# A change to a kernel

A Trainium2 kernel in Tile for eight cores. Each change is traced through the code before it is run; then its result is given, and at the end why.

## The inputs

From the reference program:

~~~python
D_MODEL = 2048
BATCH = 1
SEQ = 256
DEPTH = 2
CHUNK = 64
QBLOCK = 128
N_MIXERS = 2
N_SB_LAYERS = (DEPTH + 1) // 2
N_ML_LAYERS = DEPTH // 2
EPS = 1e-6
SB_HEADS = 16
SB_HEAD_DIM = D_MODEL // SB_HEADS
SB_WIDTH = SB_HEADS * SB_HEAD_DIM
ML_HEADS = 8
ML_QK_DIM = (D_MODEL // 2) // ML_HEADS
ML_V_DIM = D_MODEL // ML_HEADS
ML_QK_WIDTH = ML_HEADS * ML_QK_DIM
ML_V_WIDTH = ML_HEADS * ML_V_DIM
ML_IN_WIDTH = 2 * ML_QK_WIDTH + 2 * ML_V_WIDTH + 2 * ML_HEADS
N_GROUPS = 4
EXPERTS_PER_GROUP = 8
N_EXPERTS = N_GROUPS * EXPERTS_PER_GROUP
TOP_K = 2
EXPERT_FF = D_MODEL // 8
kernel_name = "hybrid_stickbreaking_mlstm_hmoe"
_drawn_inputs = setup_float32
def setup_float32(seed: int = 0) -> dict:
    key = jax.random.key(0)
    ks = jax.random.split(key, 20)
    f32 = jnp.float32
    nrm = lambda k, shape, scale: jax.random.normal(k, shape, f32) * scale
    x = nrm(ks[0], (BATCH, SEQ, D_MODEL), 1.0)
    norm_mix = 1.0 + nrm(ks[1], (DEPTH, D_MODEL), 0.01)
    norm_ffn = 1.0 + nrm(ks[2], (DEPTH, D_MODEL), 0.01)
    norm_final = 1.0 + nrm(ks[3], (D_MODEL,), 0.01)
    sb_w_in = nrm(ks[4], (N_SB_LAYERS, D_MODEL, 3 * SB_WIDTH), D_MODEL ** -0.5)
    sb_w_out = nrm(ks[5], (N_SB_LAYERS, SB_WIDTH, D_MODEL), SB_WIDTH ** -0.5)
    ml_w_in = nrm(ks[6], (N_ML_LAYERS, D_MODEL, ML_IN_WIDTH), D_MODEL ** -0.5)
    ml_b_i = nrm(ks[7], (N_ML_LAYERS, ML_HEADS), 0.1)
    ml_b_f = jnp.linspace(3.0, 6.0, ML_HEADS, dtype=f32)[None, :] + nrm(ks[8], (N_ML_LAYERS, ML_HEADS), 0.1)
    ml_g_head = 1.0 + nrm(ks[9], (N_ML_LAYERS, ML_V_WIDTH), 0.01)
    ml_w_out = nrm(ks[10], (N_ML_LAYERS, ML_V_WIDTH, D_MODEL), ML_V_WIDTH ** -0.5)
    moe_w_group = nrm(ks[11], (DEPTH, D_MODEL, N_GROUPS), D_MODEL ** -0.5)
    moe_b_group = nrm(ks[12], (DEPTH, N_GROUPS), 0.01)
    moe_w_expert = nrm(ks[13], (DEPTH, D_MODEL, N_EXPERTS), D_MODEL ** -0.5)
    moe_b_expert = nrm(ks[14], (DEPTH, N_EXPERTS), 0.01)
    moe_w1 = nrm(ks[15], (DEPTH, N_EXPERTS, D_MODEL, EXPERT_FF), D_MODEL ** -0.5)
    moe_w3 = nrm(ks[16], (DEPTH, N_EXPERTS, D_MODEL, EXPERT_FF), D_MODEL ** -0.5)
    moe_w2 = nrm(ks[17], (DEPTH, N_EXPERTS, EXPERT_FF, D_MODEL), EXPERT_FF ** -0.5)
    return {"x": x, "norm_mix": norm_mix, "norm_ffn": norm_ffn, "norm_final": norm_final,
            "sb_w_in": sb_w_in, "sb_w_out": sb_w_out,
            "ml_w_in": ml_w_in, "ml_b_i": ml_b_i, "ml_b_f": ml_b_f, "ml_g_head": ml_g_head,
            "ml_w_out": ml_w_out,
            "moe_w_group": moe_w_group, "moe_b_group": moe_b_group,
            "moe_w_expert": moe_w_expert, "moe_b_expert": moe_b_expert,
            "moe_w1": moe_w1, "moe_w3": moe_w3, "moe_w2": moe_w2}
def setup_float32(seed=0):
    import zlib
    import numpy as np
    out = dict(_drawn_inputs(seed))
    spreads = {}
    factors = {'norm_final': 34.599,
     'ml_b_i': 64.0,
     'ml_g_head': 13.208,
     'moe_b_group': 2.768,
     'moe_b_expert': 2.706}
    for name, (base, spread) in spreads.items():
        noise = np.random.default_rng([zlib.crc32(name.encode()), seed]).standard_normal(out[name].shape)
        drawn = base * np.exp(spread * noise) if base else spread * noise
        out[name] = __import__('jax').numpy.asarray(drawn.astype(out[name].dtype))
    for name, factor in factors.items():
        out[name] = (out[name] * factor).astype(out[name].dtype)
    return out
def setup_inputs():
    return {k: jnp.asarray(v).astype(jnp.bfloat16) for k, v in setup_float32(0).items()}
~~~

## The kernel

This version passes the check below. Parts that the changes do not touch are left out, as marked.

~~~python
from concourse import mybir
import concourse.bass as bass
from concourse.libnrt import PhysicalAddress, get_dma_mask_from_physical
BF = mybir.dt.bfloat16
F32 = mybir.dt.float32
I32 = mybir.dt.int32
AF = mybir.ActivationFunctionType
ALU = mybir.AluOpType
AX = mybir.AxisListType
GROUPS = [list(range(8))]
EPS = 1e-6
D = 2048
INFLIGHT = 0.875
CAP = 32
def input_shard_spec():
    c = ("core_a", "core_b", "hbm")
    return {
        "sb_w_out": (None, None, c),
        "ml_w_out": (None, None, c),
        "moe_w1": (None, c, None, None),
        "moe_w3": (None, c, None, None),
        "moe_w2": (None, c, None, None),
        "moe_w_group": (None, c, None),
        "moe_w_expert": (None, c, None),
    }
def kernel(tc, ins, outs):
    nc = tc.nc
    with ExitStack() as es:
        es.enter_context(nc.allow_low_precision(reason="bf16 operands"))
        _body(tc, nc, ins, outs, es)
from contextlib import ExitStack
def _body(tc, nc, ins, outs, es):
# ... lines 33 to 35 left out
    tmp = es.enter_context(tc.sbuf_pool(name="tmp", bufs=1))
# ... lines 37 to 39 left out
    vpid = nc.vector.partition_id()
    def big(dt=F32):
        return pp.tile([128, 512 if dt == F32 else 1024], dt, name="big", tag="big")
    def small(dt=F32):
        return ps.tile([128, 512 if dt == F32 else 1024], dt, name="small", tag="small")
    def exchange(*items):
        with tc.collective(replica_groups=GROUPS, shared_outs=[i[0] for i in items], sems=len(items)) as cc:
            ns = [cc.remote_dma_broadcast_einops(o, i, remote_sem=r, sizes={"p": 16} if "h" in pat else None, **{kind: pat}) for (o, i, kind, pat), r in zip(items, cc.sems)]
            for it, r, n in zip(items, cc.sems, ns):
                cc.wait_inc(r, n, acquire=[it[0]])
    NOSYNC = mybir.DependencyInfo(mybir.DependencyClass.NoSync, mybir.DependencyReason.SCHED_ONLY)
    SYNC = mybir.DependencyInfo(mybir.DependencyClass.Sync, mybir.DependencyReason.DATA)
    LNEXP = "natural_log_exp_and_others"
    def lnexp_after(prev):
        p = nc.scalar.preload_act_table_set(LNEXP)
        if prev is not None:
            tc.add_manual_dep(p.ins, prev.ins.name, NOSYNC, reason="table order")
    chain = []
    def wdma(out, in_, mb=0.25, free=False):
# ... lines 59 to 63 left out
        for o, i in halves:
            d = nc.sync.dma_start(out=o, in_=i)
            left = (INFLIGHT if sum(c[1] for c in chain) > 6 else 1.0) - mb
            if not free:
                for p, pmb in reversed(chain):
                    left -= pmb
                    if left < -0.01:
                        tc.add_manual_dep(d.ins, p.ins.name, SYNC, reason="dma pacing")
                        break
            chain.append((d, mb))
    vec0 = consts.tile([32, 128], BF, name="vec0")
    nc.scalar.dma_start(out=vec0[:], in_=ins["norm_mix"].rearrange("l (j p) -> (l j) p", p=128))
    x_in = ins["x"][0]
    xn = act.tile([128, 2, D], BF, name="xn", tag="xn")
# ... lines 78 to 80 left out
    vecs = consts.tile([64, 128], BF, name="vecs")
# ... lines 82 to 84 left out
    xown = act.tile([128, 2, 256], BF, name="xown")
    wq = wp.tile([128, 16, 768], BF, name="wq", tag="wq")
    wqs = ins["sb_w_in"][0].rearrange("(j p) c -> p j c", p=128)
    for s in range(3):
        for h in range(2):
            wdma(wq[:, 8 * h : 8 * h + 8, 256 * s : 256 * s + 256], wqs[:, 8 * h : 8 * h + 8, bass.ds(spid * 256 + 2048 * s, 256)], 0.5, True)
    gfb = consts.tile([128, 256], BF, name="gfb")
    wo = []
    def load_wo(i):
        w = ins["sb_w_out" if i == 0 else "ml_w_out"][0].rearrange("(j p) c -> p j c", p=128)
        wo.append(wp.tile([128, 16, 256], BF, name=f"wo{i}", tag="wo"))
        for h in range(4):
            wdma(wo[i][:, 4 * h : 4 * h + 4, :], w[:, 4 * h : 4 * h + 4, :])
    def load_moe(l):
        w13 = [wp.tile([128, 4, 4, 512], BF, name=f"w13_{q}") for q in range(4)]
        w2 = [wp.tile([128, 8, 512], BF, name=f"w2_{q}") for q in range(4)]
        for q in range(4):
            for u, nm in enumerate(("moe_w1", "moe_w3")):
                for e in range(4):
                    wdma(
                        w13[q][:, e, :, 256 * u : 256 * u + 256],
                        ins[nm][l, e, 512 * q : 512 * q + 512, :].rearrange("(j p) f -> p j f", p=128),
                    )
        for e in range(4):
            for q in range(4):
                wdma(w2[q][:, 2 * e : 2 * e + 2, :], ins["moe_w2"][l, e, :, 512 * q : 512 * q + 512].rearrange("(a p) d -> p a d", p=128))
        return w13, w2
    wifb = consts.tile([128, 2, 16], BF, name="wifb")
    nc.sync.dma_start(out=wifb[:], in_=ins["ml_w_in"][0][bass.ds(spid * 256, 256), 6144:6160].rearrange("(a p) c -> p a c", p=128))
    row = consts.tile([1, 344], BF, name="row")
    nc.sync.dma_start(out=row[:, 88:344], in_=ins["norm_final"][bass.ds(spid * 256, 256)].rearrange("(o c) -> o c", o=1))
    load_wo(0)
    moe_w = load_moe(0)
    wm = wp.tile([128, 16, 768], BF, name="wm", tag="wq")
    wms = ins["ml_w_in"][0].rearrange("(j p) c -> p j c", p=128)
    for h in range(4):
        hs = slice(4 * h, 4 * h + 4)
        wdma(wm[:, hs, 0:256], wms[:, hs, bass.ds(spid * 128 + spid % 2 * 896, 256)])
    for u in range(2):
        for h in range(4):
            hs = slice(4 * h, 4 * h + 4)
            wdma(wm[:, hs, 256 + 256 * u : 512 + 256 * u], wms[:, hs, bass.ds(spid * 256 + 2048 + 2048 * u, 256)])
    lnexp_after(None)
    identf = consts.tile([128, 128], F32, name="identf")
    nc.gpsimd.memset(identf[:], 0.0)
    nc.gpsimd.affine_select(out=identf[:], in_=identf[:], pattern=[[-1, 128]], compare_op=ALU.not_equal, fill=1.0, base=0, channel_multiplier=1)
    ident = consts.tile([128, 128], BF, name="ident")
    nc.vector.tensor_copy(ident[:], identf[:])
    gT = consts.tile([128, 6, 16], F32, name="gT")
    onesb = consts.tile([128, 128], BF, name="onesb")
    nc.vector.memset(onesb[:], 1.0)
    mbias = consts.tile([128, 128], BF, name="mbias")
    nc.gpsimd.memset(mbias[:], 0.0)
    nc.gpsimd.affine_select(out=mbias[:], in_=mbias[:], pattern=[[1, 128]], compare_op=ALU.is_gt, fill=-1e30, base=0, channel_multiplier=-1)
    uincl = consts.tile([128, 128], F32, name="uincl")
    nc.gpsimd.memset(uincl[:], 1.0)
    nc.gpsimd.affine_select(out=uincl[:], in_=uincl[:], pattern=[[1, 128]], compare_op=ALU.is_ge, fill=0.0, base=0, channel_multiplier=-1)
    nrev = consts.tile([128, 128], F32, name="nrev")
    nc.gpsimd.memset(nrev[:], -1.0)
    nc.gpsimd.affine_select(out=nrev[:], in_=nrev[:], pattern=[[-1, 128]], compare_op=ALU.is_ge, fill=0.0, base=0, channel_multiplier=1)
    epsb = consts.tile([128, 1], F32, name="epsb")
    nc.vector.memset(epsb[:], EPS)
    onesf = consts.tile([128, 128], F32, name="onesf")
    nc.vector.memset(onesf[:], 1.0)
    nonesf = consts.tile([128, 128], F32, name="nonesf")
    nc.vector.memset(nonesf[:], -1.0)
    oneb = consts.tile([128, 1], BF, name="oneb")
    nc.vector.memset(oneb[:], 1.0)
    ustr = consts.tile([128, 128], BF, name="ustr")
    nc.gpsimd.memset(ustr[:], 1.0)
    nc.gpsimd.affine_select(out=ustr[:], in_=ustr[:], pattern=[[1, 128]], compare_op=ALU.is_gt, fill=0.0, base=0, channel_multiplier=-1)
    iota1 = consts.tile([128, 32], BF, name="iota1")
    nc.gpsimd.iota(iota1[:], pattern=[[1, 32]], base=1, channel_multiplier=0, allow_small_or_imprecise_dtypes=True)
    rep = consts.tile([32, 4, 8, 16], BF, name="rep")
    nc.gpsimd.memset(rep[:], 0.0)
    nc.gpsimd.affine_select(out=rep[:], in_=rep[:], pattern=[[-1, 4], [-4, 8], [0, 16]], compare_op=ALU.not_equal, fill=1.0, base=0, channel_multiplier=1)
    sl_i = consts.tile([128, 1], I32, name="sl_i")
    nc.gpsimd.iota(sl_i[:], pattern=[[0, 1]], base=0, channel_multiplier=1)
    nc.vector.tensor_single_scalar(sl_i[:], sl_i[:], 15, op=ALU.bitwise_and)
    sidl = consts.tile([128, 2], F32, name="sidl")
    for h in range(2):
        nc.vector.tensor_scalar(sidl[:, h : h + 1], sl_i[:], 1.0 + 16 * h, None, ALU.add)
    cbias = consts.tile([128, 128], BF, name="cbias")
    nc.gpsimd.memset(cbias[:], 0.0)
    nc.gpsimd.affine_select(out=cbias[:], in_=cbias[:], pattern=[[1, 128]], compare_op=ALU.is_ge, fill=1e30, base=0, channel_multiplier=-1)
    wrb = consts.tile([128, 2, 2, 36], BF, name="wrb")
# ... lines 171 to 178 left out
    rbb = consts.tile([128, 2, 36], BF, name="rbb")
    mlb = consts.tile([128, 2, 8], BF, name="mlb")
    def rstd_of(ssq, n, name):
        v = tmp.tile([128, 2], F32, name="rv")
        nc.scalar.activation(v[:], ssq, AF.Ln, scale=1.0 / n, bias=epsb[:])
        r = act.tile([128, 2], F32, name=name)
        nc.scalar.activation(r[:], v[:], AF.Exp, scale=-0.5)
        return r
    E = mybir.EngineType
    es.enter_context(tc.manual_schedule(engines={E.PE, E.DVE, E.Activation}))
    mm = lambda o, l, r, st=False: nc.tensor.matmul(o, lhsT=l, rhs=r, start=st, stop=True, skip_group_check=True)
    def warm(n, after=None):
        pt = small()
        for i in range(n):
            d = nc.tensor.matmul(pt[:].rearrange("p (a b) -> p a b", a=4), lhsT=ident[:], rhs=onesb[:].unsqueeze(1).to_broadcast([128, 4, 128]), start=True, stop=True)
            if after is not None and i == 0:
                tc.add_manual_dep(d.ins, after.ins.name, SYNC, reason="clock")
    def gains(dst, v, n):
        pt = small(BF)
        nc.tensor.transpose(pt[:, 0:n], v[:], ident[0:n, 0:n])
        nc.vector.tensor_copy(dst, pt[:, 0:n].rearrange("p (a b) -> p a b", b=16))
    warm(6)
    gains(gT[:, 0:2, :], vec0, 32)
    ssq0 = act.tile([128, 2, 2], F32, name="ssq0")
    junk = act.tile([128, 1024], BF, name="junk", tag="C")
    hT = act.tile([128, 16, 256], BF, name="hT")
    lo = act.tile([128, 16, 256], BF, name="lo", tag="lo")
    tps = []
    for q in range(4):
# ... lines 208 to 212 left out
        if q % 2 == 0:
            nc.vector.tensor_tensor(hT[:, 4 * q : 4 * q + 4, :], tp[:].rearrange("p (k t) -> p k t", k=4), gT[:, 0, 4 * q : 4 * q + 4].unsqueeze(2).to_broadcast([128, 4, 256]), ALU.mult)
        else:
            for k in range(4):
                nc.scalar.activation(hT[:, 4 * q + k, :], tp[:, 256 * k : 256 * k + 256], AF.Copy, scale=gT[:, 0, 4 * q + k : 4 * q + k + 1])
    for h in range(2):
        for a in range(2):
            nc.scalar.activation(junk[:], xn[:, a, 1024 * h : 1024 * h + 1024], AF.Square, accum_out=ssq0[:, a, h : h + 1])
    for j in range(16):
        nc.vector.scalar_tensor_tensor(lo[:, j, :], tps[j // 4][:, 256 * (j % 4) : 256 * (j % 4) + 256], gT[:, 0, j : j + 1], hT[:, j, :], ALU.mult, ALU.subtract)
    ss0 = act.tile([128, 2], F32, name="ss0")
    nc.vector.tensor_tensor(ss0[:], ssq0[:, :, 0], ssq0[:, :, 1], ALU.add)
    rs0 = rstd_of(ss0[:], D, "rs0")
    rB = act.tile([128, 1, 256], F32, name="rB", tag="pay")
    def proj_t(pt, s, half):
        for h in range(2):
            for j in range(8 * half, 8 * half + 8):
                nc.tensor.matmul(pt[:, 256 * h : 256 * h + 256], lhsT=wq[:, j, 256 * s + 128 * h : 256 * s + 128 * h + 128], rhs=hT[:, j, :], start=(j + h == 0), stop=(j == 15), skip_group_check=True)
    qT = act.tile([128, 2, 256], BF, name="qT")
    kT = act.tile([128, 2, 256], BF, name="kT")
# ... lines 233 to 239 left out
    for a in range(2):
        nc.tensor.matmul(prb[:, 128 * a : 128 * a + 128], lhsT=rs0[:, a : a + 1].to_broadcast([128, 128]), rhs=identf[:], start=True, stop=True)
    nc.scalar.activation(rB[:, 0, :], prb[:, 0:256], AF.Copy)
    rBb = rB[:].to_broadcast([128, 2, 256])
    for pt, dst, c in ((pq, qT, 128.0**-0.5), (pk, kT, 1.0)):
        nc.vector.scalar_tensor_tensor(dst[:], pt[:].rearrange("p (a b) -> p a b", a=2), c, rBb, ALU.mult, ALU.mult)
    vN = act.tile([128, 2, 256], F32, name="vN", tag="n2")
    pv0 = [big(), None]
    def proj_v0(a, u):
        for j in range(16):
            nc.tensor.matmul(pv0[a][:, 0:256], lhsT=(hT, lo)[u][:, j, 128 * a : 128 * a + 128], rhs=wq[:, j, 512:768], start=(u + j == 0), stop=(u + j == 16))
    proj_v0(0, 0)
    gains(gT[:, 2:6, :], vecs, 64)
# ... lines 253 to 262 left out
    for h in range(2):
        az = act.tile([128, 384], F32, name=f"az{h}", tag=("gB", "x2T")[h])
        nc.scalar.activation(az[:], zs[h][:, 0:384], AF.Abs)
        nc.scalar.activation(az[:], az[:], AF.Exp, scale=-1.0)
        nc.scalar.activation(az[:], az[:], AF.Ln, bias=1.0)
        sp = act.tile([128, 384], F32, name=f"sp{h}", tag=("xg", "r1")[h])
        nc.vector.scalar_tensor_tensor(sp[:], zs[h][:, 0:384], 0.0, az[:], ALU.max, ALU.add)
        sps.append(sp)
    nc.scalar.activation(vN[:, 0, :], pv0[0][:, 0:256], AF.Copy, scale=rs0[:, 0:1])
    gown = consts.tile([128, 6, 2], F32, name="gown")
    nc.vector.tensor_copy(gown[:], gT[:, :, bass.ds(vpid * 2, 2)])
    nc.vector.tensor_copy(xown[:], xn[:, :, bass.ds(vpid * 256, 256)])
    def suffix(h):
        z, sp = zs[h], sps[h]
        mm(z[:, 0:256], nrev[:], sp[:, 0:256])
        mm(z[:, 128:256], nonesf[:], sp[:, 256:384])
        mm(z[:, 256:384], nrev[:], sp[:, 256:384])
        A = act.tile([128, 384], F32, name=f"A{h}", tag=("gB", "x2T")[h])
        nc.scalar.activation(A[:], z[:, 0:384], AF.Exp)
        return A
    A = [suffix(0)]
    pv0[1] = big()
# ... lines 285 to 291 left out
    oT = act.tile([128, 2, 256], BF, name="oT")
# ... lines 293 to 301 left out
    mlbo = consts.tile([128, 2, 1], F32, name="mlbo")
    nc.vector.tensor_copy(mlbo[:], mlb[:, :, bass.ds(vpid, 1)])
    wr = consts.tile([128, 2, 2, 36], F32, name="wr")
    wif = consts.tile([128, 2, 16], F32, name="wif")
# ... lines 306 to 308 left out
        nc.gpsimd.tensor_scalar(wif[:, dt, :], wifb[:, dt, :], gown[:, 1, dt : dt + 1], None, ALU.mult)
    def out_proj(l, oT, px):
        gdiag = act.tile([128, 2, 128], F32, name="gdiag")
        for dt in range(2):
            nc.gpsimd.tensor_scalar(gdiag[:, dt, :], identf[:], gown[:, 2 + l, dt : dt + 1], None, ALU.mult)
        oall = act.tile([128, 2, 8, 256], BF, name="oall", tag="lo")
        exchange(*[(oall[:, h, :, 128 * a : 128 * a + 128], oT[:, h, 128 * a : 128 * a + 128], "repeat", "R p t -> S p R t") for h in range(2) for a in range(2)])
        warm(12)
        for h in range(2):
            for a in range(2):
                ts = slice(128 * a, 128 * a + 128)
                for dt in range(2):
                    for r in range(8):
                        mm(px[dt][:, ts], wo[l][:, 2 * r + h, 128 * dt : 128 * dt + 128], oall[:, h, r, ts])
        return gdiag
    def router(l, px, gdiag, xT):
        sq = act.tile([128, 2, 256], BF, name="sq")
        nc.vector.tensor_copy(xT[:, 0, :], px[0][:, 0:256])
        nc.vector.tensor_tensor(sq[:, 0, :], xT[:, 0, :], xT[:, 0, :], ALU.mult)
        nc.vector.tensor_copy(xT[:, 1, :], px[1][:, 0:256])
        nc.scalar.activation(sq[:, 1, :], px[1][:, 0:256], AF.Square)
        pst = small()
        pn = [big(), big()]
        for dt in range(2):
            for a in range(2):
                mm(pst[:, 37 * a : 37 * a + 36], xT[:, dt, 128 * a : 128 * a + 128], wr[:, l, dt, :], a + dt == 0)
        for dt in range(2):
            for a in range(2):
                mm(pst[:, 37 * a + 36 : 37 * a + 37], sq[:, dt, 128 * a : 128 * a + 128], oneb[:])
        payL = act.tile([128, 74], F32, name="payL")
        nc.vector.tensor_copy(payL[:], pst[:, 0:74])
        recL = act.tile([128, 8, 74], F32, name="recL")
        exchange((recL[:], payL[:], "repeat", "R p f -> S p R f"))
        for a in range(2):
            for dt in range(2):
                mm(pn[a][:, 128 * dt : 128 * dt + 128], xT[:, dt, 128 * a : 128 * a + 128], gdiag[:, dt, :], dt == 0)
        warm(5)
        ssm = act.tile([128, 2], F32, name="ssm")
        nc.vector.tensor_reduce(ssm[:], recL[:].rearrange("p r (a c) -> p a c r", a=2)[:, :, 36, :], AX.X, ALU.add)
        st = act.tile([128, 2, 37], F32, name="st")
        got = nc.vector.tensor_reduce(st[:].rearrange("p a b -> p (a b)"), recL[:].rearrange("p r c -> p c r"), AX.X, ALU.add)
        warm(6, got)
        rs = rstd_of(ssm[:], D, "rs_moe")
        pay = act.tile([128, 2, 256], BF, name="pay", tag="pay")
        for a in range(2):
            nc.scalar.activation(pay[:, a, :], pn[a][:, 0:256], AF.Copy, scale=rs[:, a : a + 1])
        lg = act.tile([128, 2, 36], F32, name="lg")
        for a in range(2):
            nc.vector.scalar_tensor_tensor(lg[:, a, :], st[:, a, 0:36], rs[:, a : a + 1], rbb[:, l, :], ALU.mult, ALU.add)
        gm = tmp.tile([128, 2, 1], F32, name="gm")
        nc.vector.tensor_reduce(gm[:], lg[:, :, 0:4], AX.X, ALU.max)
        msk = tmp.tile([128, 2, 4], F32, name="msk")
        nc.vector.tensor_tensor(msk[:], lg[:, :, 0:4], gm[:].to_broadcast([128, 2, 4]), ALU.is_lt)
        el = act.tile([128, 2, 32], F32, name="el")
        for a in range(2):
            nc.vector.scalar_tensor_tensor(
                el[:, a, :].rearrange("p (g e) -> p g e", g=4), msk[:, a, :].unsqueeze(2).to_broadcast([128, 4, 8]), -1e30,
                lg[:, a, 4:36].rearrange("p (g e) -> p g e", g=4), ALU.mult, ALU.add)
        m8 = tmp.tile([128, 2, 8], F32, name="m8")
        for a in range(2):
            nc.vector.max(m8[:, a, :], el[:, a, :])
        sel = act.tile([128, 2, 32], BF, name="sel")
        nc.vector.tensor_tensor(sel[:], el[:], m8[:, :, 1:2].to_broadcast([128, 2, 32]), ALU.is_ge)
        ppos = small()
        nc.tensor.matmul(ppos[:, 0:32], lhsT=ustr[:], rhs=sel[:, 0, :], start=True, stop=True)
        nc.tensor.matmul(ppos[:, 32:64], lhsT=ustr[:], rhs=sel[:, 1, :], start=True, stop=False)
        nc.tensor.matmul(ppos[:, 32:64], lhsT=onesb[:], rhs=sel[:, 0, :], start=False, stop=True)
        warm(1)
        pm1 = act.tile([128, 2, 32], BF, name="pm1")
        nc.vector.scalar_tensor_tensor(pm1[:], ppos[:, 0:64].rearrange("p (a e) -> p a e", a=2), 1.0, sel[:], ALU.add, ALU.mult)
        ptp = small(BF)
        for a in range(2):
            nc.tensor.transpose(ptp[0:32, 128 * a : 128 * a + 128], pm1[:, a, :], ident[:])
        pcnt = small()
        for a in range(2):
            nc.tensor.matmul(pcnt[0:1, 0:32], lhsT=oneb[:], rhs=sel[:, a, :], start=(a == 0), stop=(a == 1))
        pmT = act.tile([32, 256], BF, name="pmT")
        nc.scalar.activation(pmT[:], ptp[0:32, 0:256], AF.Copy)
        S = act.tile([128, 2, 32, 32], BF, name="S", tag="hT")
        for c, a in ((1, 1), (0, 0), (0, 1), (1, 0)):
            eng, op = (nc.gpsimd, ALU.subtract) if c * a else (nc.vector, ALU.is_equal)
            eng.tensor_tensor(S[:, a, 16 * c : 16 * c + 16], iota1[:].unsqueeze(1).to_broadcast([128, 16, 32]), pm1[:, a, 16 * c : 16 * c + 16].unsqueeze(2).to_broadcast([128, 16, 32]), op)
        nc.vector.tensor_scalar(S[:, 1, 16:32], S[:, 1, 16:32], 0.0, None, ALU.is_equal)
        xd = act.tile([128, 2, 8, 128], BF, name="xd", tag="lo")
        xt = act.tile([128, 2, 8, 128], BF, name="xt", tag="xn")
        for c in range(2):
            pts = [big(), big()]
            for a in range(2):
                for dt in range(2):
                    mm(pts[dt][:], pay[:, a, 128 * dt : 128 * dt + 128], S[:, a, 16 * c : 16 * c + 16].rearrange("p e s -> p (e s)"), a == 0)
            nc.scalar.activation(xd[:, 0, 4 * c : 4 * c + 4].rearrange("p r s -> p (r s)"), pts[0][:], AF.Copy)
            nc.vector.tensor_copy(xd[:, 1, 4 * c : 4 * c + 4].rearrange("p r s -> p (r s)"), pts[1][:])
        exchange(*[(xt[:, dt], xd[:, dt], "rearrange", "R p S c -> S p R c") for dt in range(2)])
        cnt = act.tile([1, 1], I32, name="cnt")
        nc.vector.tensor_reduce(cnt[:], pcnt[0:1, 0:32], AX.X, ALU.max)
        _, cv = nc.values_load_multi_w_load_instructions(cnt[:], min_val=0, max_val=256, skip_runtime_bounds_check_because="a count of 0/1 entries over 256 tokens")
        prep = []
        for e2 in range(2):
            pt = small() if e2 == 0 else big()
            for e in range(2):
                nc.tensor.matmul(pt[:, 256 * e : 256 * e + 256], lhsT=rep[:, 2 * e2 + e].rearrange("p r s -> p (r s)"), rhs=pmT[:], start=True, stop=True)
            prep.append(pt)
        warm(7)
        gd = tmp.tile([128, 2, 4], F32, name="gd")
        nc.vector.tensor_tensor(gd[:], lg[:, :, 0:4], gm[:].to_broadcast([128, 2, 4]), ALU.subtract)
        ge = tmp.tile([128, 2, 4], F32, name="ge")
        nc.scalar.activation(ge[:], gd[:], AF.Exp)
        ed = tmp.tile([128, 2, 32], F32, name="ed")
        e2 = tmp.tile([128, 2, 1], F32, name="e2")
        gs = tmp.tile([128, 2, 1], F32, name="gs")
        nc.vector.tensor_tensor(ed[:], el[:], m8[:, :, 0:1].to_broadcast([128, 2, 32]), ALU.subtract)
        nc.vector.tensor_tensor(e2[:], m8[:, :, 1:2], m8[:, :, 0:1], ALU.subtract)
        nc.vector.tensor_reduce(gs[:], ge[:], AX.X, ALU.add)
        nc.scalar.activation(ed[:], ed[:], AF.Exp)
        nc.scalar.activation(e2[:], e2[:], AF.Exp)
        dn = tmp.tile([128, 2, 1], F32, name="dn")
        nc.vector.scalar_tensor_tensor(dn[:], e2[:], 1.0, gs[:], ALU.add, ALU.mult)
        nc.vector.reciprocal(dn[:], dn[:])
        gates = act.tile([128, 2, 32], F32, name="gates")
        nc.vector.tensor_tensor(gates[:], ed[:], dn[:].to_broadcast([128, 2, 32]), ALU.mult)
        Sg = act.tile([128, 2, 4, 32], BF, name="Sg")
        for a in range(2):
            nc.vector.tensor_tensor(Sg[:, a], S[:, a, bass.ds(vpid * 4, 4)], gates[:, a, bass.ds(vpid * 4, 4)].unsqueeze(2).to_broadcast([128, 4, 32]), ALU.mult)
        sc = act.tile([128, 2, 4, 256], BF, name="sc", tag="sc")
        for e2 in range(2):
            for h in range(2):
                nc.vector.tensor_scalar(sc[:, h, 2 * e2 : 2 * e2 + 2, :].rearrange("p a b -> p (a b)"), prep[e2][:], sidl[:, h : h + 1], None, ALU.is_equal)
        return pay, gates, cv, pm1, Sg, sc, xt
    def moe(l, px, gdiag, xT, w13, w2, while_sent):
        pay, gates, cv, pm1, Sg, sc, xt = router(l, px, gdiag, xT)
        with tc.If(cv[0] > CAP):
            overflow(xT, pay, gates, pm1, w13, w2)
        nc.scalar.preload_act_table_set("silu_and_others")
        warm(3)
        hp = big()
        for dt in range(2):
            for r in range(8):
                for e in range(4):
                    nc.tensor.matmul(hp[32 * e : 32 * e + 32, :], lhsT=xt[:, dt, r, 32 * e : 32 * e + 32], rhs=w13[r // 2][:, e, 2 * (r % 2) + dt, :], start=(dt + r == 0), stop=(dt + r == 8), tile_position=(0, 32 * e))
            if dt == 0:
                pg = small()
                for a in range(2):
                    nc.tensor.matmul(pg[:, 2:3], lhsT=Sg[:, a].rearrange("p e s -> p (e s)"), rhs=oneb[:], start=(a == 0), stop=(a == 1))
                gsl = act.tile([128, 1], F32, name="gsl")
                nc.vector.tensor_copy(gsl[:], pg[:, 2:3])
        si = tmp.tile([128, 256], F32, name="si")
        hid = act.tile([128, 256], BF, name="hid")
        hidT = act.tile([128, 2, 128], BF, name="hidT")
        for f in range(2):
# ... lines 458 to 465 left out
        par = act.tile([128, 8, 256], BF, name="par", tag="C")
        parf = par[:].rearrange("p a b -> p (a b)")
        prec = act.tile([128, 6, 256], BF, name="prec")
        precl = act.tile([128, 2, 256], BF, name="precl", tag="xown")
        def evac(i, p, col, pt, w):
            if i % 2:
                nc.scalar.activation(parf[p, col : col + w], pt[p, 0:w], AF.Copy, scale=gsl[p, :])
            else:
                nc.vector.tensor_scalar(parf[p, col : col + w], pt[p, 0:w], gsl[p, :], None, ALU.mult)
        p3, p1 = slice(0, 96), slice(96, 128)
        for dc in range(4):
            pt = big()
            for f in range(2):
                for e in range(3):
                    nc.tensor.matmul(pt[32 * e : 32 * e + 32, :], lhsT=hidT[:, f, 32 * e : 32 * e + 32], rhs=w2[dc][:, 2 * e + f, :], start=(f == 0), stop=(f == 1), tile_position=(0, 32 * e))
            evac(dc, p3, 512 * dc, pt, 512)
        def last(pt, f, col, w):
            nc.tensor.matmul(pt[p1, 0:w], lhsT=hidT[:, f, 96:128], rhs=w2[col // 512][:, 6 + f, col % 512 : col % 512 + w], start=(f == 0), stop=(f == 1), tile_position=(0, 96))
        for i, bank in enumerate((big, small, small)):
            pt = bank()
# ... lines 486 to 492 left out
        for h in range(2):
            evac(1 - h, p1, 1536 + 256 * h, pl[h], 256)
        pat = "R (h p) S c -> S (R p) h c"
        exchange((prec[:], par[p3], "rearrange", pat), (precl[:], par[p1], "rearrange", pat))
        slots = [prec[:, q] if q < 6 else precl[:, q - 6] for q in range(8)], [sc[:, q % 2, q // 2] for q in range(8)]
        while_sent(*slots)
        wake = tmp.tile([1, 1], F32, name="wake")
        lnexp_after(nc.scalar.activation(wake[:], xT[0:1, 0, 0:1], AF.Square))
        return slots
    def overflow(xT, pay, gates, pm1, w13, w2):
        gov = act.tile([128, 2, 4], F32, name="gov")
        nc.vector.tensor_scalar(gov[:], pm1[:, :, bass.ds(vpid * 4, 4)], CAP + 0.5, None, ALU.is_gt)
        nc.vector.tensor_tensor(gov[:], gov[:], gates[:, :, bass.ds(vpid * 4, 4)], ALU.mult)
        rec = wp.tile([128, 8, 512], BF, name="rec", tag="wo")
        exchange((rec[:], pay[:].rearrange("p a c -> p (a c)"), "repeat", "R p f -> S p R f"))
        xf = act.tile([128, 16, 256], BF, name="xf", tag="hT")
        with tc.For_i(0, 8, 1) as j2:
            pt = small()
            for k in range(2):
                for a in range(2):
                    nc.tensor.matmul(pt[:, 256 * k + 128 * a : 256 * k + 128 * a + 128], lhsT=rec[:, bass.ds(j2, 1), 256 * a + 128 * k : 256 * a + 128 * k + 128].rearrange("p o c -> p (o c)"), rhs=ident[:], start=True, stop=True)
            nc.vector.tensor_copy(xf[:, bass.ds(j2 * 2, 2), :].rearrange("p a b -> p (a b)"), pt[:])
        fpar = act.tile([128, 2, 8, 256], BF, name="fpar", tag="lo")
        fh = act.tile([128, 2, 4, 256], BF, name="fh", tag="C")
        with tc.For_i(0, 4, 1) as e:
            for a in range(2):
                pt = small()
                for j in range(16):
                    nc.tensor.matmul(pt[:], lhsT=xf[:, j, 128 * a : 128 * a + 128], rhs=w13[j // 4][:, bass.ds(e, 1), j % 4, :].rearrange("p o c -> p (o c)"), start=(j == 0), stop=(j == 15))
                sf = tmp.tile([128, 256], F32, name="si")
                nc.scalar.activation(sf[:], pt[:, 0:256], AF.Silu)
                hf = tmp.tile([128, 256], F32, name="jn")
                nc.vector.tensor_tensor(hf[:], pt[:, 256:512], sf[:], ALU.mult)
                hb = tmp.tile([128, 256], BF, name="hb")
                nc.vector.tensor_scalar(hb[:], hf[:], gov[:, a, bass.ds(e, 1)], None, ALU.mult)
                pq = small(BF)
                for f in range(2):
                    nc.tensor.transpose(pq[:, 128 * f : 128 * f + 128], hb[:, 128 * f : 128 * f + 128], ident[:])
                nc.vector.tensor_copy(fh[:, a, bass.ds(e, 1), :].rearrange("p o c -> p (o c)"), pq[:, 0:256])
        with tc.For_i(0, 2, 1) as a:
            for dc in range(4):
                pt = small()
                for ef in range(8):
                    nc.tensor.matmul(pt[:], lhsT=fh[:, bass.ds(a, 1), ef // 2, 128 * (ef % 2) : 128 * (ef % 2) + 128].rearrange("p o c -> p (o c)"), rhs=w2[dc][:, ef, :], start=(ef == 0), stop=(ef == 7))
                nc.vector.tensor_copy(fpar[:, bass.ds(a, 1), 2 * dc : 2 * dc + 2, :].rearrange("p o r c -> p (o r c)"), pt[:])
        frec = wp.tile([128, 2, 8, 256], BF, name="frec", tag="wo")
        exchange(*[(frec[:, a], fpar[:, a], "rearrange", "R p S c -> S p R c") for a in range(2)])
        fs = act.tile([128, 512], F32, name="fs", tag="gB")
        for a in range(2):
            nc.vector.tensor_reduce(fs[:, 256 * a : 256 * a + 256], frec[:, a].rearrange("p r c -> p c r"), AX.X, ALU.add)
        for dt in range(2):
            pt = small()
            for a in range(2):
                nc.tensor.transpose(pt[:, 128 * a : 128 * a + 128], fs[:, 256 * a + 128 * dt : 256 * a + 128 * dt + 128], identf[:])
            nc.vector.tensor_tensor(xT[:, dt, :], xT[:, dt, :], pt[:, 0:256], ALU.add)
    px = [big(), big()]
    for dt in range(2):
        for a in range(2):
            mm(px[dt][:, 128 * a : 128 * a + 128], xown[:, a, 128 * dt : 128 * dt + 128], ident[:], a == 0)
    gdiag = out_proj(0, oT, px)
    x1T = act.tile([128, 2, 256], F32, name="x1T", tag="r1")
    pc = []
    def combine0(prec, sc, qs):
        for dt in range(2):
            for q in qs:
                mm(pc[dt][:, 0:256], prec[q][:, 128 * dt : 128 * dt + 128], sc[q], q == 0)
    def sent0(prec, sc):
        warm(4)
        pc.extend([big(), big()])
        combine0(prec, sc, range(6))
        warm(2)
    prec, sc = moe(0, px, gdiag, x1T, *moe_w, sent0)
    load_wo(1)
    moe_w = load_moe(1)
    x2T = act.tile([128, 2, 256], F32, name="x2T", tag="x2T")
    payA = act.tile([128, 256], BF, name="payA")
    payB = act.tile([128, 256], BF, name="payB")
    payG = act.tile([128, 8, 2, 3], F32, name="payG")
    pays = [payA[:], payB[:]]
    sq = act.tile([128, 2, 256], BF, name="sq")
    pts = []
    combine0(prec, sc, range(6, 8))
    for dt in range(2):
        pt = pc[dt]
        nc.vector.tensor_tensor(x2T[:, dt, :], x1T[:, dt, :], pt[:, 0:256], ALU.add)
        nc.scalar.activation(pays[dt], x2T[:, dt, :], AF.Copy, scale=gown[:, 1, dt : dt + 1])
        nc.vector.tensor_tensor(sq[:, dt, :], x2T[:, dt, :], x2T[:, dt, :], ALU.mult)
# ... lines 580 to 586 left out
    for a in range(2):
        nc.vector.tensor_copy(payG[:, :, a, 0:2], pssv[:, a, 0:16].rearrange("p (g h) -> p h g", g=2))
    nc.vector.tensor_copy(payG[:, :, :, 2], pssv[:, :, 16].unsqueeze(1).to_broadcast([128, 8, 2]))
    recA = act.tile([128, 8, 256], BF, name="recA", tag="xn")
    recB = act.tile([128, 8, 256], BF, name="recB", tag="hT")
    recG = act.tile([128, 8, 6], F32, name="recG")
    pair = act.tile([128, 2, 256], BF, name="pair", tag="kT")
# ... lines 594 to 606 left out
    def proj_qk(u, js):
        for j in js:
            mm1(pqk[:, 256 * u : 256 * u + 256], wm[:, j, 128 * u : 128 * u + 128], xg1(j), j, j + u == 0)
    def proj_v(a, js):
        for j in js:
            mm1(pv[:, 256 * a : 256 * a + 256], xg1(j)[:, 128 * a : 128 * a + 128], wm[:, j, 256:512], j, j + a == 0)
    def proj_o(a, js):
        for j in js:
            mm1(po[a][:, 0:256], xg1(j)[:, 128 * a : 128 * a + 128], wm[:, j, 512:768], j, j == 0)
    ev, od = range(0, 16, 2), range(1, 16, 2)
    warm(4)
    proj_qk(0, ev)
    proj_qk(1, ev)
# ... lines 620 to 622 left out
    st1 = act.tile([128, 2, 3], F32, name="st1")
    nc.vector.tensor_reduce(st1[:].rearrange("p a c -> p (a c)"), recG[:].rearrange("p r c -> p c r"), AX.X, ALU.add)
    rs1 = rstd_of(st1[:, :, 2], D, "rs1")
    ifv = act.tile([128, 2, 2], F32, name="ifv")
    for a in range(2):
        nc.vector.scalar_tensor_tensor(ifv[:, a, :], st1[:, a, 0:2], rs1[:, a : a + 1], mlbo[:].rearrange("p g o -> p (g o)"), ALU.mult, ALU.add)
    lf = act.tile([128, 2], F32, name="lf")
    af = tmp.tile([128, 2], F32, name="af")
    nc.scalar.activation(af[:], ifv[:, :, 1], AF.Abs)
    nc.scalar.activation(af[:], af[:], AF.Exp, scale=-1.0)
    nc.scalar.activation(af[:], af[:], AF.Ln, bias=1.0)
    rsk = act.tile([128, 2], F32, name="rsk")
    nc.vector.tensor_scalar(rsk[:], rs1[:], 128.0**-0.5, None, ALU.mult)
    ir1 = act.tile([128, 2], F32, name="ir1")
    nc.vector.reciprocal(ir1[:], rs1[:])
    nc.vector.scalar_tensor_tensor(lf[:], ifv[:, :, 1], 0.0, af[:], ALU.min, ALU.subtract)
    qk = act.tile([128, 2, 256], BF, name="qk", tag="qT")
    mine, other = vpid % 2, (vpid + 1) % 2
    nc.vector.tensor_copy(snd, pqk[:, bass.ds(other * 256, 256)])
    nc.vector.tensor_copy(qk[:, bass.ds(mine, 1), :].rearrange("p o t -> p (o t)"), pqk[:, bass.ds(mine * 256, 256)])
    for arm in tc.SwitchCoreId([E.Pool], n=128):
        peer = PhysicalAddress.from_phys(arm.pa.phys ^ 1)
# ... lines 645 to 653 left out
    bc = act.tile([128, 2], F32, name="bc")
    nc.vector.tensor_copy(bc[:], pb[:, 0:2])
    ac = act.tile([128, 2], F32, name="ac")
    nc.vector.tensor_tensor(ac[:], ifv[:, :, 0], bc[:], ALU.subtract)
    par_ = small()
    for a in range(2):
        nc.tensor.matmul(par_[0:1, 128 * a : 128 * a + 128], lhsT=ac[:, a : a + 1], rhs=identf[:], start=True, stop=True)
    arow = act.tile([1, 256], F32, name="arow")
    nc.vector.tensor_copy(arow[:], par_[0:1, 0:256])
    mrow = act.tile([1, 256], F32, name="mrow")
    nc.vector.tensor_tensor_scan(mrow[:], arow[:], arow[:], 0.0, ALU.max, ALU.max)
    proj_v(1, od[:4])
    proj_v(0, ev[4:])
    proj_v(0, od[4:])
    nc.vector.tensor_copy(qk[:, bass.ds(other, 1), :].rearrange("p o t -> p (o t)"), rq)
    pkq = big()
    mm(pkq[:, 0:256], qk[:, 1, 0:128], qk[:, 0, :], True)
# ... lines 671 to 680 left out
    ex = act.tile([128, 384], F32, name="ex", tag="hid")
    nc.scalar.activation(ex[:, 0:256], pm[:, 0:256], AF.Exp, scale=-1.0, bias=ac[:, 0:1])
    nc.scalar.activation(ex[:, 256:384], pm[:, 256:384], AF.Exp, scale=-1.0, bias=ac[:, 1:2])
    emm = act.tile([128, 2], F32, name="emm")
    nc.vector.tensor_tensor(emm[:], bc[:], pm[:, 384:386], ALU.add)
    nc.scalar.activation(emm[:], emm[:], AF.Exp, scale=-1.0)
    WT = act.tile([128, 384], BF, name="WT")
    nc.vector.scalar_tensor_tensor(WT[:, 0:256], pkq[:, 0:256], rsk[:, 0:1], ex[:, 0:256], ALU.mult, ALU.mult)
    nc.vector.scalar_tensor_tensor(WT[:, 256:384], pkq[:, 256:384], rsk[:, 1:2], ex[:, 256:384], ALU.mult, ALU.mult)
    vx = act.tile([128, 2, 256], BF, name="vx")
# ... lines 691 to 694 left out
    so = act.tile([128, 2, 256], F32, name="so", tag="gB")
    def clamp(a):
        nc.vector.tensor_scalar(so[:, a, :], po[a][:, 0:256], rs1[:, a : a + 1], -80.0, ALU.mult, ALU.max)
    def soexp(a):
        nc.scalar.activation(so[:, a, :], so[:, a, :], AF.Exp, scale=-1.0)
    def soln(a):
        nc.scalar.activation(so[:, a, :], so[:, a, :], AF.Ln, bias=1.0)
# ... lines 702 to 714 left out
    cd = act.tile([128, 2], F32, name="cd")
    nc.scalar.activation(cd[:], pden[:, 0:2], AF.Abs)
    nc.vector.tensor_tensor(cd[:], cd[:], emm[:], ALU.max)
    nc.vector.reciprocal(cd[:], cd[:])
    cd2 = act.tile([128, 2], F32, name="cd2")
    nc.vector.scalar_tensor_tensor(cd2[:], cd[:], 1.0 / 256, cd[:], ALU.mult, ALU.mult)
    soln(0)
    ssn = tmp.tile([128, 2], F32, name="ssn")
    jn = tmp.tile([128, 256], F32, name="jn")
# ... lines 724 to 726 left out
    lcd = act.tile([128, 2], F32, name="lcd")
# ... lines 728 to 730 left out
    for a in range(2):
        nc.scalar.activation(ssn[:, a : a + 1], ssn[:, a : a + 1], AF.Exp, scale=-0.5, bias=lcd[:, a : a + 1])
    clamp(1)
    soexp(1)
    soln(1)
    soexp(1)
    og = act.tile([128, 2, 256], BF, name="og", tag="kT")
    for a in range(2):
        nc.vector.scalar_tensor_tensor(og[:, a, :], pn[a][:, 0:256], ssn[:, a : a + 1], so[:, a, :], ALU.mult, ALU.mult)
    px = [big(), big()]
    for dt in range(2):
        mm(px[dt][:, 0:256], identf[:], x2T[:, dt, :], True)
    tp = [small(BF), small(BF)]
    oT1 = act.tile([128, 2, 256], BF, name="oT")
# ... lines 745 to 748 left out
    nc.scalar.activation(oT1[:, 1, :], tp[1][:, 0:256], AF.Copy, scale=gown[:, 5, 1:2])
    gdiag = out_proj(1, oT1, px)
    x3T = act.tile([128, 2, 256], F32, name="x3T", tag="r1")
    p4 = []
    def combine1(prec, sc, qs):
        for a in range(2):
            for q in qs:
                mm(p4[a][:, 0:256], sc[q][:, 128 * a : 128 * a + 128], prec[q])
    def sent1(prec, sc):
        warm(1)
        p4.extend([big() for a in range(2)])
        for a in range(2):
            for dt in range(2):
                mm(p4[a][:, 128 * dt : 128 * dt + 128], x3T[:, dt, 128 * a : 128 * a + 128], identf[:], dt == 0)
        combine1(prec, sc, range(6))
    prec, sc = moe(1, px, gdiag, x3T, *moe_w, sent1)
    payf = [act.tile([128, 256], BF, name=f"payf{a}") for a in range(2)]
    recf = act.tile([128, 2, 8, 256], BF, name="recf", tag="hT")
    ssf = act.tile([128, 2, 1], F32, name="ssf")
    rsf = act.tile([128, 2, 8, 1], F32, name="rsf")
    jf = [act.tile([128, 256], BF, name=f"jf{a}", tag=("hid", "kT")[a]) for a in range(2)]
    combine1(prec, sc, range(6, 8))
    square = lambda a: nc.scalar.activation(jf[a][:], p4[a][:, 0:256], AF.Square, accum_out=ssf[:, a, :])
    weigh = lambda a: nc.vector.tensor_tensor(payf[a][:], p4[a][:, 0:256], gfb[:], ALU.mult)
# ... lines 773 to 778 left out
    ob = act.tile([128, 2, 8, 256], BF, name="ob", tag="xn")
    v = [tmp.tile([128, 1], F32, name=f"vf{a}") for a in range(2)]
# ... lines 781 to 789 left out
~~~

## The check

Each version is built for the chip and then run in the instruction-level simulator with its race detector on. The run must end, and the outputs must be finite and agree with the reference within bounds. A version can fail by a data race, a semaphore race, a deadlock, NaN or inf, wrong values, a read of memory that it has not written, or a refusal by the build. The simulator fills memory that was never written with NaN and refuses most reads of bytes that still belong to an earlier tile. Tile gives a tile its slot at its first write; tiles of one tag take their slots in the order in which the code first writes them, while other ready work may be reordered; a deadlock over slots is found when the kernel is built.

## Change 1, to the kernel above

~~~diff
--- before.py
+++ after.py
@@ -321,7 +321,26 @@
                     for r in range(8):
                         mm(px[dt][:, ts], wo[l][:, 2 * r + h, 128 * dt : 128 * dt + 128], oall[:, h, r, ts])
         return gdiag
-    def router(l, px, gdiag, xT):
+    def gates_of(lg, gm, el, m8):
+        gd = tmp.tile([128, 2, 4], F32, name="gd")
+        nc.vector.tensor_tensor(gd[:], lg[:, :, 0:4], gm[:].to_broadcast([128, 2, 4]), ALU.subtract)
+        ge = tmp.tile([128, 2, 4], F32, name="ge")
+        nc.scalar.activation(ge[:], gd[:], AF.Exp)
+        ed = tmp.tile([128, 2, 32], F32, name="ed")
+        e2 = tmp.tile([128, 2, 1], F32, name="e2")
+        gs = tmp.tile([128, 2, 1], F32, name="gs")
+        nc.vector.tensor_tensor(ed[:], el[:], m8[:, :, 0:1].to_broadcast([128, 2, 32]), ALU.subtract)
+        nc.vector.tensor_tensor(e2[:], m8[:, :, 1:2], m8[:, :, 0:1], ALU.subtract)
+        nc.vector.tensor_reduce(gs[:], ge[:], AX.X, ALU.add)
+        nc.scalar.activation(ed[:], ed[:], AF.Exp)
+        nc.scalar.activation(e2[:], e2[:], AF.Exp)
+        dn = tmp.tile([128, 2, 1], F32, name="dn")
+        nc.vector.scalar_tensor_tensor(dn[:], e2[:], 1.0, gs[:], ALU.add, ALU.mult)
+        nc.vector.reciprocal(dn[:], dn[:])
+        gates = act.tile([128, 2, 32], F32, name="gates")
+        nc.vector.tensor_tensor(gates[:], ed[:], dn[:].to_broadcast([128, 2, 32]), ALU.mult)
+        return gates
+    def router(l, px, gdiag, xT, w13, w2):
         sq = act.tile([128, 2, 256], BF, name="sq")
         nc.vector.tensor_copy(xT[:, 0, :], px[0][:, 0:256])
         nc.vector.tensor_tensor(sq[:, 0, :], xT[:, 0, :], xT[:, 0, :], ALU.mult)
@@ -384,6 +403,8 @@
             nc.tensor.matmul(pcnt[0:1, 0:32], lhsT=oneb[:], rhs=sel[:, a, :], start=(a == 0), stop=(a == 1))
         pmT = act.tile([32, 256], BF, name="pmT")
         nc.scalar.activation(pmT[:], ptp[0:32, 0:256], AF.Copy)
+        cnt = act.tile([1, 1], I32, name="cnt")
+        nc.vector.tensor_reduce(cnt[:], pcnt[0:1, 0:32], AX.X, ALU.max)
         S = act.tile([128, 2, 32, 32], BF, name="S", tag="hT")
         for c, a in ((1, 1), (0, 0), (0, 1), (1, 0)):
             eng, op = (nc.gpsimd, ALU.subtract) if c * a else (nc.vector, ALU.is_equal)
@@ -399,9 +420,9 @@
             nc.scalar.activation(xd[:, 0, 4 * c : 4 * c + 4].rearrange("p r s -> p (r s)"), pts[0][:], AF.Copy)
             nc.vector.tensor_copy(xd[:, 1, 4 * c : 4 * c + 4].rearrange("p r s -> p (r s)"), pts[1][:])
         exchange(*[(xt[:, dt], xd[:, dt], "rearrange", "R p S c -> S p R c") for dt in range(2)])
-        cnt = act.tile([1, 1], I32, name="cnt")
-        nc.vector.tensor_reduce(cnt[:], pcnt[0:1, 0:32], AX.X, ALU.max)
         _, cv = nc.values_load_multi_w_load_instructions(cnt[:], min_val=0, max_val=256, skip_runtime_bounds_check_because="a count of 0/1 entries over 256 tokens")
+        with tc.If(cv[0] > CAP):
+            overflow(xT, pay, gates_of(lg, gm, el, m8), pm1, w13, w2)
         prep = []
         for e2 in range(2):
             pt = small() if e2 == 0 else big()
@@ -409,37 +430,18 @@
                 nc.tensor.matmul(pt[:, 256 * e : 256 * e + 256], lhsT=rep[:, 2 * e2 + e].rearrange("p r s -> p (r s)"), rhs=pmT[:], start=True, stop=True)
             prep.append(pt)
         warm(7)
-        gd = tmp.tile([128, 2, 4], F32, name="gd")
-        nc.vector.tensor_tensor(gd[:], lg[:, :, 0:4], gm[:].to_broadcast([128, 2, 4]), ALU.subtract)
-        ge = tmp.tile([128, 2, 4], F32, name="ge")
-        nc.scalar.activation(ge[:], gd[:], AF.Exp)
-        ed = tmp.tile([128, 2, 32], F32, name="ed")
-        e2 = tmp.tile([128, 2, 1], F32, name="e2")
-        gs = tmp.tile([128, 2, 1], F32, name="gs")
-        nc.vector.tensor_tensor(ed[:], el[:], m8[:, :, 0:1].to_broadcast([128, 2, 32]), ALU.subtract)
-        nc.vector.tensor_tensor(e2[:], m8[:, :, 1:2], m8[:, :, 0:1], ALU.subtract)
-        nc.vector.tensor_reduce(gs[:], ge[:], AX.X, ALU.add)
-        nc.scalar.activation(ed[:], ed[:], AF.Exp)
-        nc.scalar.activation(e2[:], e2[:], AF.Exp)
-        dn = tmp.tile([128, 2, 1], F32, name="dn")
-        nc.vector.scalar_tensor_tensor(dn[:], e2[:], 1.0, gs[:], ALU.add, ALU.mult)
-        nc.vector.reciprocal(dn[:], dn[:])
-        gates = act.tile([128, 2, 32], F32, name="gates")
-        nc.vector.tensor_tensor(gates[:], ed[:], dn[:].to_broadcast([128, 2, 32]), ALU.mult)
-        Sg = act.tile([128, 2, 4, 32], BF, name="Sg")
-        for a in range(2):
-            nc.vector.tensor_tensor(Sg[:, a], S[:, a, bass.ds(vpid * 4, 4)], gates[:, a, bass.ds(vpid * 4, 4)].unsqueeze(2).to_broadcast([128, 4, 32]), ALU.mult)
         sc = act.tile([128, 2, 4, 256], BF, name="sc", tag="sc")
         for e2 in range(2):
             for h in range(2):
                 nc.vector.tensor_scalar(sc[:, h, 2 * e2 : 2 * e2 + 2, :].rearrange("p a b -> p (a b)"), prep[e2][:], sidl[:, h : h + 1], None, ALU.is_equal)
-        return pay, gates, cv, pm1, Sg, sc, xt
+        gates = gates_of(lg, gm, el, m8)
+        nc.scalar.preload_act_table_set("silu_and_others")
+        Sg = act.tile([128, 2, 4, 32], BF, name="Sg")
+        for a in range(2):
+            nc.vector.tensor_tensor(Sg[:, a], S[:, a, bass.ds(vpid * 4, 4)], gates[:, a, bass.ds(vpid * 4, 4)].unsqueeze(2).to_broadcast([128, 4, 32]), ALU.mult)
+        return Sg, sc, xt
     def moe(l, px, gdiag, xT, w13, w2, while_sent):
-        pay, gates, cv, pm1, Sg, sc, xt = router(l, px, gdiag, xT)
-        with tc.If(cv[0] > CAP):
-            overflow(xT, pay, gates, pm1, w13, w2)
-        nc.scalar.preload_act_table_set("silu_and_others")
-        warm(3)
+        Sg, sc, xt = router(l, px, gdiag, xT, w13, w2)
         hp = big()
         for dt in range(2):
             for r in range(8):
@@ -505,7 +507,7 @@
         nc.vector.tensor_tensor(gov[:], gov[:], gates[:, :, bass.ds(vpid * 4, 4)], ALU.mult)
         rec = wp.tile([128, 8, 512], BF, name="rec", tag="wo")
         exchange((rec[:], pay[:].rearrange("p a c -> p (a c)"), "repeat", "R p f -> S p R f"))
-        xf = act.tile([128, 16, 256], BF, name="xf", tag="hT")
+        xf = act.tile([128, 16, 256], BF, name="xf", tag="lo")
         with tc.For_i(0, 8, 1) as j2:
             pt = small()
             for k in range(2):
~~~

### Trace

1. The hunks in order.
 - `gates_of` is new. It allocates tmp tiles gd, ge, ed, e2, gs, dn and the act tile gates. `router` gains w13 and w2.
 - `cnt`'s reduce of `pcnt[0:1, 0:32]` moves up, ahead of S.
 - The register load stays after the xt exchange. `tc.If` with `overflow` now follows it, ahead of `prep`, and its argument builds a gates tile inside the branch.
 - The old gates and Sg block goes. sc comes first, then a second `gates_of`, the silu preload and Sg. Three values are returned.
 - `moe` loses its If, its preload and `warm(3)`.
 - `xf` changes tag from "hT" to "lo".

2. Names. `gates_of(lg, gm, el, m8)` takes its four operands as arguments and finds tmp, act and nc in `_body`. The call inside the If comes after lg, gm, el and m8 are written: `nc.vector.max(m8[:, a, :], ...)` and `scalar_tensor_tensor(el...)` both precede `sel`. `overflow` is a closure defined after `router`, but its first call comes through `moe(0, ...)`, below both definitions. `return Sg, sc, xt` matches the three-name unpack. In the printed part of `moe`, no later line uses pay, gates, cv or pm1. Lines 458 to 465 are not printed; nothing is assumed of them.

3. The early `cnt`. The writers of `pcnt[0:1, 0:32]` are two matmuls, a=0 with start and a=1 with stop, both issued before the reduce. The reduce is on the Vector engine and reads one PSUM input into a 4-byte SBUF tile, which is legal. Could Vector now wait on something behind itself? The matmuls need oneb and sel. PE reaches them after the ptp transposes, which need pm1, and pm1 is Vector work ahead of the reduce. No cycle appears. A PE write and a Vector read of one bank at once is the PSUM hazard the Trainium skill's PSUM page describes, and the reduce's data dependency orders the read after both matmuls. pcnt's bank is released earlier than before.

4. Small-bank order after the move. The allocations run ppos, warm(1), ptp, pcnt, then overflow's pt and pq if built, then prep[0], warm(7), and later pg. Does any of overflow's tiles need a bank held by a tile whose reader comes later? ptp's reader is the pmT copy and pcnt's reader is cnt, both issued before the If. The old order entered overflow with prep written and already read by sc; the new one enters with no live small tile. Inside, pt of pass a is last read by `hf`, and pq by the fh copy, each before the next request beyond a pair. After the If, prep[0] is held until sc while warm(7) takes one more tile, the same pair as in the old text. The big tiles pts are read by the two xd copies before the exchange, and overflow requests no big tile.

5. What is still needed across the branch? S is in tag "hT", and Sg reads it after the If through `S[:, a, bass.ds(vpid * 4, 4)]`. An `xf` still in "hT" would have had to replace S before Sg read it. The changed line puts xf in "lo", so the S bytes stay. pmT has its own tag, is read by prep after the If, and is not written in overflow. pm1, pay and iota1 are not overwritten there either. The tmp tiles of overflow are si, jn and hb, while gm and m8 carry other names.

6. The "lo" tag now runs oall, xd, xf, fpar. xd's last read is the xt exchange's send, ahead of the If. xf is 16 × 256 × 2 = 8192 bytes per partition and fpar 2 × 8 × 256 × 2 = 8192, so the slot does not grow beyond oall's 8192. Could fpar destroy xf while still read? xf is written in the j2 loop: trip 0 fills rows 0 and 1, trip 3 rows 6 and 7, trip 7 rows 14 and 15. The e loop reads all 16 rows on trips 0 to 3. fpar is only declared before that loop; its first write is in the third loop over a, after the last xf read. Since a slot is taken at first write, even one buffer gives xd, then xf, then fpar, without a wait on a later instruction. If two or more exist, the order is looser still.

7. Remote writes into "lo". oall is written by peers, but its exchange is waited on by `cc.wait_inc(..., acquire=[it[0]])` and its matmuls end before xd's first write. Layer 1's oall is a new shared output whose tile follows fpar. xf itself is written only by the local Vector copy, so no peer's DMA meets it.

8. Collectives inside the branch. Each core takes the branch by `cv[0] > CAP`. sel comes from recL, which every core receives in full, so all cores form the same count over 256 tokens. Thus either all eight cores enter the two exchanges or none does. Their place is still after the xt exchange and before the prec exchange, the same on every core.

9. Two `gates_of` expansions. The first gates tile is last read by `gov`, inside the If. The second is first written after the branch. Its writers in the fall-through case are all present after the If: gd, ge, ed, e2, gs, dn, then the product. Nothing outside the If reads a tile written only inside it, so an untaken branch leaves no NaN. The values equal the old ones, because lg, el, gm and m8 are unchanged.

10. Is Sg or sc changed by order? sc reads prep and sidl; Sg reads S and the second gates. Both writers precede. In the overflow case Sg still covers slots 1 to 32 and gov the rest, by `CAP + 0.5`. overflow's last act adds to xT, whose next reader is the wake activation or sent0's later sum, still after it.

11. Activation tables. Inside the branch, Exp is followed by Silu; after the branch Exp follows again without an explicit preload. On an untaken path the ln/exp set is still active. The Trainium skill's ScalarE page says a back-end pass puts a load before every activation needing one, so the Exp after the join does not depend on the branch's Silu set. The new preload follows the last Exp of `gates_of` on the scalar queue, and no Exp or Ln is printed between it and the FFN.

12. Removing `warm(3)` drops matmuls into a scratch bank that no line reads. hp's operands xt and w13 keep their own dependencies.

13. Weighing. The riskiest new access is Sg's read of S after a branch that once took the hT slot; `tag="lo"` on xf closes it. The second is fpar replacing xf, closed by its first write coming after the e loop. What is left is the builder's handling of same-named tiles both inside and after an If, where no printed line makes a conflict. The forecast is a pass.

Verdict before the run: it passes the check (chance of passing: 83 in 100).

### Result

The version passed the check.

## Why change 1 passed

A near version deadlocked:

~~~text
concourse.bass_interp.DeadlockException: Deadlock detected!
Tile xf_878 (needed by I-852, BassTileConditionalBlock from kernel.py::424) is waiting for a slot of tag 'hT' of pool 'act' (bufs=1); all of that tag's slots are held by S_815.
If the tiles on a line above must be live at the same time, raise bufs= for their tag or give some of them another tag.
Core 0, ins I-1036, InstMatmult from kernel.py::430 deadlocked waiting for instruction I-852, BassTileConditionalBlock from kernel.py::424 to start in instruction I-1036
Core 0, ins I-1036, InstMatmult from kernel.py::430 deadlocked waiting for instruction I-1032, InstMatmult from kernel.py::548 to start in instruction I-1036
[cut]
~~~

From that version to this one:

~~~diff
--- before.py
+++ after.py
@@ -508,5 +508,5 @@
         rec = wp.tile([128, 8, 512], BF, name="rec", tag="wo")
         exchange((rec[:], pay[:].rearrange("p a c -> p (a c)"), "repeat", "R p f -> S p R f"))
-        xf = act.tile([128, 16, 256], BF, name="xf", tag="hT")
+        xf = act.tile([128, 16, 256], BF, name="xf", tag="lo")
         with tc.For_i(0, 8, 1) as j2:
             pt = small()
~~~

The place that could most easily break is the "hT" slot. S is written with `tag="hT"`, and after the change `tc.If(cv[0] > CAP)` stands before the line that last reads it, `nc.vector.tensor_tensor(Sg[:, a], S[:, a, bass.ds(vpid * 4, 4)], ...)`. Anything first written inside the branch under tag "hT" needs S released, while S is released only after a read that follows the branch.

The line that keeps this right is `xf = act.tile([128, 16, 256], BF, name="xf", tag="lo")`. In "lo" the holder is xd, whose last printed read is the xt exchange, ahead of the If; fpar is first written after the last loop that reads xf.

The near version differs in that tag alone. Its message says the conditional block needs `xf_878`, waiting on tag 'hT' of pool 'act' (bufs=1), held by `S_815`. It does not name the reader that keeps S; the Sg product is the only reader of S that the code places after the block. In the kernel before the change Sg was built inside `router`, ahead of the If in `moe`, so S was finished before overflow took its slot.

The rule, from the message and the settled facts: a slot is handed on only when its holder's reads are done, and the whole conditional block waits for it.

On a chip. No chip run of this version is shown, and a pass in the simulator leaves that open.

The trace in hindsight. Step 5 decided it: `xf` left in "hT" "would have had to replace S before Sg read it", and the near version's run confirms the blocked slot. Step 6 closes the new tag; its 8192 bytes recount correctly for xf, fpar and oall.

False: step 10, xT's "next reader is the wake activation or sent0's later sum". `sent0` passes `range(6)` to `combine0`, which does not read xT; the wake activation reads it, then the x2T sum outside `sent0`. In layer 1 `sent1` reads x3T first, before wake. All follow the branch, so the closure stands.

Step 4's pair of small banks is a guess, since the pool lines are left out. The pass settles the doubt in step 13 about same-named tiles inside and after the If.

To carry over. When a conditional block moves ahead of a read, check each tile first written inside the block: if its tag's only slot is held by a tile read after the block, and the order kept by `tc.manual_schedule` (as here on Vector) stops that read from going ahead of the block, the build deadlocks.
